# A change to a kernel

A Trainium2 kernel in Tile for eight cores. Each change is traced through the code before it is run; then its result is given, and at the end why.

## The inputs

From the reference program:

~~~python
D_MODEL = 1024
BATCH = 1
SEQ = 512
DEPTH = 2
N_BRANCH = 4
BRANCH_W = 256
SGU_GROUPS = 4
SGU_GD = BRANCH_W // SGU_GROUPS
SGU_CHUNK = 128
ATT_HEADS = 4
ATT_HD = 64
IDX_HEADS = 8
IDX_HD = 64
TOPK_MAX = 256
QBLOCK = 128
ROPE_THETA = 10000.0
MLSTM_HEADS = 4
MLSTM_HD = 64
MLSTM_CHUNK = 128
CONV_WIDTH = 3
D_FF = 4 * D_MODEL
EPS = 1e-6
SPLIT_SIZES = (
    BRANCH_W, BRANCH_W,
    ATT_HEADS * ATT_HD, ATT_HEADS * ATT_HD, ATT_HEADS * ATT_HD,
    IDX_HEADS * IDX_HD, IDX_HD, IDX_HEADS,
    MLSTM_HEADS * MLSTM_HD, MLSTM_HEADS * MLSTM_HD, MLSTM_HEADS * MLSTM_HD, MLSTM_HEADS * MLSTM_HD,
    MLSTM_HEADS, MLSTM_HEADS,
    BRANCH_W, BRANCH_W, BRANCH_W,
    N_BRANCH * D_MODEL,
)
IN_W = sum(SPLIT_SIZES)
kernel_name = "hybrid_gated_parallel_mixers"
_drawn_inputs = setup_float32
def setup_float32(seed: int = 0) -> dict:
    key = jax.random.key(0)
    ks = jax.random.split(key, 20)
    f32 = jnp.float32
    def nrm(k, shape, scale):
        return jax.random.normal(k, shape, f32) * scale
    def gain(k, shape):
        return 1.0 + 0.02 * jax.random.normal(k, shape, f32)
    f_bias = jnp.linspace(3.0, 6.0, MLSTM_HEADS, dtype=f32)[None, :] + 0.1 * jax.random.normal(ks[11], (DEPTH, MLSTM_HEADS), f32)
    return {
        "x": nrm(ks[0], (BATCH, SEQ, D_MODEL), 1.0),
        "ln_mix": gain(ks[1], (DEPTH, D_MODEL)),
        "w_in": nrm(ks[2], (DEPTH, D_MODEL, IN_W), D_MODEL ** -0.5),
        "sgu_norm": gain(ks[3], (DEPTH, BRANCH_W)),
        "sgu_w": nrm(ks[4], (DEPTH, SGU_GROUPS, SGU_CHUNK, SGU_CHUNK), SGU_CHUNK ** -0.5),
        "sgu_b": gain(ks[5], (DEPTH, SGU_GROUPS, SGU_CHUNK)),
        "q_norm": gain(ks[6], (DEPTH, ATT_HD)),
        "k_norm": gain(ks[7], (DEPTH, ATT_HD)),
        "kidx_norm": gain(ks[8], (DEPTH, IDX_HD)),
        "mlstm_i_bias": nrm(ks[10], (DEPTH, MLSTM_HEADS), 0.1),
        "mlstm_f_bias": f_bias,
        "mlstm_norm": gain(ks[12], (DEPTH, MLSTM_HEADS * MLSTM_HD)),
        "conv_w": nrm(ks[13], (DEPTH, CONV_WIDTH, BRANCH_W), CONV_WIDTH ** -0.5),
        "w_branch": nrm(ks[14], (DEPTH, N_BRANCH, BRANCH_W, D_MODEL), BRANCH_W ** -0.5),
        "w_out": nrm(ks[15], (DEPTH, D_MODEL, D_MODEL), D_MODEL ** -0.5),
        "ln_mlp": gain(ks[16], (DEPTH, D_MODEL)),
        "w_up": nrm(ks[17], (DEPTH, D_MODEL, D_FF), D_MODEL ** -0.5),
        "w_down": nrm(ks[18], (DEPTH, D_FF, D_MODEL), D_FF ** -0.5),
    }
def setup_float32(seed=0):
    import zlib
    import numpy as np
    out = dict(_drawn_inputs(seed))
    spreads = {}
    factors = {'sgu_norm': 8.0,
     'sgu_b': 6.31,
     'q_norm': 8.0,
     'k_norm': 8.0,
     'kidx_norm': 6.444,
     'mlstm_i_bias': 8.0,
     'mlstm_norm': 7.934}
    for name, (base, spread) in spreads.items():
        noise = np.random.default_rng([zlib.crc32(name.encode()), seed]).standard_normal(out[name].shape)
        drawn = base * np.exp(spread * noise) if base else spread * noise
        out[name] = __import__('jax').numpy.asarray(drawn.astype(out[name].dtype))
    for name, factor in factors.items():
        out[name] = (out[name] * factor).astype(out[name].dtype)
    return out
def setup_inputs():
    return {k: jnp.asarray(v).astype(jnp.bfloat16) for k, v in setup_float32(0).items()}
~~~

## The kernel

This version passes the check below. Parts that the changes do not touch are left out, as marked.

~~~python
import numpy as np
import concourse.bass as bass
from concourse import mybir
NC8 = 8
F16 = mybir.dt.float16
BF = mybir.dt.bfloat16
F32 = mybir.dt.float32
I16 = mybir.dt.int16
ACT = mybir.ActivationFunctionType
ALU = mybir.AluOpType
AX = mybir.AxisListType
ALL8 = ("core_a", "core_b", "hbm")
GROUPS = [list(range(8))]
EPS = 1e-6
# ... lines 15 to 18 left out
O_AU, O_AV, O_BQ, O_BK, O_BV, O_QI, O_KI, O_WI = 0, 256, 512, 768, 1024, 1280, 1792, 1856
O_CQ, O_CK, O_CV, O_CO, O_CI, O_CF, O_DB, O_DC, O_DX = 1864, 2120, 2376, 2632, 2888, 2892, 2896, 3152, 3408
# ... lines 21 to 32 left out
def _tables():
    import ml_dtypes
    half = 32
    inv = np.float32(10000.0) ** (-np.arange(half, dtype=np.float32) * 2.0 / 64)
    ang = np.arange(512, dtype=np.float32)[:, None] * inv[None, :]
    cos, sin = np.cos(ang), np.sin(ang)
    i64 = np.arange(64)
# ... lines 40 to 47 stand in the diff
        j = np.arange(8)
        f32[c, :, 0:128] = np.eye(128)
        f32[c, :, 128:256] = 1.0
        f32[c, :, 256:264] = np.where(j < c, 0.0, NEG)[None]
# ... lines 52 to 58 left out
        f32[c, :, 306:370] = np.tile(cT, (4, 1))
        f32[c, :, 370:434] = np.tile(np.concatenate([-sT, sT], 0), (2, 1))
        sel = np.zeros((128, 4, 128), np.float32)
        for tt in range(4):
# ... lines 63 to 69 stand in the diff
        f16[c, 0:64, 384:448] = np.concatenate([cos[t], cos[t]], 1)
        f16[c, 0:64, 448:512] = np.concatenate([-sin[t], sin[t]], 1)
        f16[c, :, 512:576] = np.tile(np.eye(64), (2, 1))
        tl = np.tril(np.ones((64, 64)))
# ... lines 74 to 78 left out
        f16[c, 0:64, 704:832] = np.tile(np.eye(64), (1, 2))
        ct, st_ = cos[tok].T, sin[tok].T
# ... lines 81 to 88 left out
        e2 = np.tile(np.eye(64), (1, 2))
# ... lines 90 to 92 left out
def kernel(tc, ins, outs):
    nc = tc.nc
    V, S, G, PE = nc.vector, nc.scalar, nc.gpsimd, nc.tensor
# ... lines 96 to 100 left out
    with contextlib.ExitStack() as st:
        cp = st.enter_context(tc.sbuf_pool(name="const", bufs=1))
        wp = st.enter_context(tc.sbuf_pool(name="wts", bufs=2))
        bp = st.enter_context(tc.sbuf_pool(name="big", bufs=1))
        sp = st.enter_context(tc.sbuf_pool(name="work", bufs=1))
        pb = st.enter_context(tc.psum_pool(name="pbig", bufs=4))
        ps = st.enter_context(tc.psum_pool(name="psml", bufs=4))
        def pbig(shape=(128, 512), dt=F32, name="pbt"):
            return pb.tile(list(shape), dt, name=name, tag="pb")
        def psml(shape, dt=F32, name="pst"):
            return ps.tile(list(shape), dt, name=name, tag="ps")
# ... lines 112 to 116 left out
        c32 = cp.tile([128, t32.shape[2]], F32, name="c32")
        c16 = cp.tile([128, t16.shape[2]], F16, name="c16")
        cbf = cp.tile([128, tbf.shape[2]], BF, name="cbf")
        nc.sync.dma_start(out=cbf[:], in_=dbf[bass.ds(pid, 1)].rearrange("o p f -> (o p) f"))
# ... lines 121 to 139 stand in the diff
        def alloc_w():
            w = {}
            w["w1"] = wp.tile([128, 8, CW], BF, name="w1", bufs=1)
            w["wx"] = wp.tile([128, 8, 584], BF, name="wx", bufs=1)
# ... lines 144 to 152 left out
            w["sg"] = wp.tile([64, 256], BF, name="sg", bufs=1)
# ... lines 154 to 183 left out
        def load_big(l, names, after=None):
# ... lines 185 to 202 left out
        for l in range(2):
            LW.append(alloc_w())
            load_small(l)
            if l == 0:
# ... lines 207 to 215 stand in the diff
                    inc += cc.remote_dma_broadcast_einops(dst, src, remote_sem=recv, **kw)
                cc.wait_inc(recv, inc, acquire=dsts)
                return cc.last_trigger
        AG = dict(repeat="R p f -> S p R f")
# ... lines 220 to 273 left out
            mn = wp.tile([64, 256], F32, name="mnh", bufs=1)
# ... lines 275 to 283 left out
        def perm(ap, tt):
            return ap[:, 128 * tt:128 * tt + 128]
# ... lines 286 to 289 left out
        def send(xg, xcur, nwarm=14):
            X = bp.tile([128, 8, 512], F16, name="X")
            trig = gather((X[:], xg[:], AG))
            xq = bp.tile([128, 512], BF, name="xq")
            S.activation(out=xq[:], in_=xcur[:], func=ACT.Square)
            pst = psml([128, 4])
            for tt in range(4):
                PE.matmul(pst[:, tt:tt + 1], lhsT=perm(xq[:], tt), rhs=onesbf[:], start=True, stop=True)
# ... lines 298 to 304 stand in the diff
            ss = sp.tile([128, 4], F32, name="ss", bufs=2)
# ... lines 306 to 324 stand in the diff
        px = psml([128, 4, 128], BF)
        for t in range(4):
            PE.transpose(px[:, t, :], xin[:, t, :], idbf)
        gx0 = cp.tile([128, 1], F32, name="gx0")
        V.tensor_copy(out=gx0[:], in_=LW[0]["gx"][:, 0:1])
# ... lines 330 to 335 stand in the diff
        R1 = R1i[:].bitcast(F16)
        R2 = bp.tile([64, 9, 256], F16, name="R2")
        G.memset(R1i[:, 0, :], 0)
        G.memset(R2[:, 0, :], 0.0)
        v1 = bp.tile([64, 4, 65], F16, name="v1")
        G.memset(v1[:], 1.0)
        qbd = bp.tile([128, 2, 2, 64], F16, name="qbd")
# ... lines 343 to 350 left out
        st.enter_context(tc.manual_schedule(engines={ET.PE, ET.DVE, ET.Activation}))
        prep(0)
        for l in range(2):
            w = LW[l]
            if l == 0:
                X, sta, trig = send(xg, xs)
                load_big(0, ["w1", "wg"], trig)
            pki = pbig()
            for k in range(8):
                PE.matmul(pki[:], lhsT=w["wki"][:, k, :], rhs=X[:, k, :], start=(k == 0), stop=(k == 7))
            Xo = bp.tile([128, 8, 64], F16, name="Xo")
# ... lines 362 to 370 stand in the diff
            pown = psml([64, 16])
            for k in range(8):
                PE.matmul(pown[:], lhsT=Xo[:, k, :], rhs=w["wsm"][:, k, :], start=(k == 0), stop=(k == 7))
            pqi = psml([128, 4, 64])
# ... lines 375 to 377 left out
            qproj(0)
# ... lines 379 to 398 stand in the diff
            S.copy(out=kid[:], in_=pkd[:])
# ... lines 400 to 405 left out
            V.tensor_tensor(out=qa[:], in0=pqi[:], in1=cosT.unsqueeze(1).broadcast_to([128, 4, 64]), op=ALU.mult)
            pw = psml([128, 8])
            PE.matmul(pw[:], lhsT=dup16, rhs=wi16[:], start=True, stop=True)
# ... lines 409 to 436 stand in the diff
                PE.matmul(pi[:], lhsT=iqbd[:, j].rearrange("p h t -> p (h t)"), rhs=kid[:], start=True, stop=True)
                rl = sp.tile([128, 512], F16, name="rl", bufs=4)
                if j % 2 == 0:
                    S.activation(out=rl[:], in_=pi[:], func=ACT.Relu, scale=rsq[:, 0:1])
# ... lines 441 to 447 stand in the diff
            psc2 = psml([128, 256])
            for j in range(4):
                for s in range(2):
                    PE.matmul(psc2[64 * s:64 * s + 64], lhsT=wsel[:, j, :], rhs=rls[j][:, 256 * s:256 * s + 256], start=(j == 0), stop=(j == 3))
# ... lines 452 to 458 stand in the diff
            PE.transpose(pif[:, 1, :], own[:, 12:16], id32[0:64, 0:64])
            proj(2)
            proj(3)
            scw = sp.tile([128, 256], F32, name="scw")
            m8 = sp.tile([128, 128], F32, name="m8")
            def topk_steps():
# ... lines 465 to 498 stand in the diff
            S.activation(out=wk[:], in_=gl[:], func=ACT.Exp, bias=nmc[:, 0:1])
# ... lines 500 to 568 stand in the diff
            pk = psml([128, 4, 64], F16)
            for j in (2, 3, 0, 1):
                PE.transpose(pk[:, j, :], qkr[:, 2 * j:2 * j + 2, :].rearrange("p h d -> p (h d)"), id16[0:64, 0:64])
# ... lines 572 to 708 stand in the diff
            guT = sp.tile([128, 2, 64], F16, name="guT")
            S.copy(out=guT[:], in_=pgu[:])
            pzc = psml([128, 2, 64])
            for a in range(2):
                for k in range(3):
                    PE.matmul(pzc[:, a, :], lhsT=w["cwd"][:, a, k, :], rhs=zT[:, a, k:k + 64], start=(k == 0), stop=(k == 2))
            pm = psml([128, 2, 64])
            for g in range(4):
                o = pm[64 * (g % 2):64 * (g % 2) + 64, g // 2, :]
# ... lines 718 to 735 stand in the diff
            mm_ = sp.tile([64, 128], F32, name="mm_")
# ... lines 737 to 745 left out
            YB = sp.tile([128, 2, 64], F16, name="YB")
# ... lines 747 to 774 left out
            for j in range(2):
                po = psml([128, 128])
                for tt in range(4):
                    PE.matmul(po[:], lhsT=Vr[:, tt, 128 * j:128 * j + 128], rhs=PTs[j][:, tt, :], start=(tt == 0), stop=(tt == 3))
# ... lines 779 to 785 stand in the diff
            Ms = bp.tile([128, 512], F16, name="Ms")
            MA = bp.tile([128, 8, 512], F16, name="MA", tag="g8", bufs=3)
# ... lines 788 to 799 left out
            trig = gather((MA[:], Ms[:], AG))
# ... lines 801 to 811 left out
            X2, sta2, trig = send(xg, x1)
# ... lines 813 to 817 left out
            for f in range(4):
                pu = pbig()
                for k in range(8):
# ... lines 821 to 827 stand in the diff
                S.activation(out=U[:, f, :], in_=ur[:], func=ACT.Square)
            DS = bp.tile([128, 8, 512], BF, name="DS", tag="g8", bufs=3)
# ... lines 830 to 846 left out
            if l == 0:
# ... lines 848 to 851 left out
                X, sta, trig = send(xg, xs)
# ... lines 853 to 859 left out
        V.tensor_copy(out=os_[:], in_=pot[:].rearrange("p t c -> p (t c)"))
# ... lines 861 to 865 left out
~~~

## The check

Each version is built for the chip and then run in the instruction-level simulator with its race detector on. The run must end, and the outputs must be finite and agree with the reference within bounds. A version can fail by a data race, a semaphore race, a deadlock, NaN or inf, wrong values, a read of memory that it has not written, or a refusal by the build. The simulator fills memory that was never written with NaN and refuses most reads of bytes that still belong to an earlier tile. Tile gives a tile its slot at its first write; tiles of one tag take their slots in the order in which the code first writes them, while other ready work may be reordered; a deadlock over slots is found when the kernel is built. The race detector takes semaphore waits and drains, with what follows from them, as order. Queue order serves between TensorE's matmuls and transposes, except in the row-tile case below; on another engine it does not order a compute instruction's write after an earlier compute instruction's read, whatever the distance. It also counts as data races, when nothing orders them, two engines on one PSUM bank and 32-partition quadrant, reads included; two matmuls from different row tiles of one tiling mode into one bank and quadrant; and two Pool instructions in which different Q7 cores both read or both write the same 16 partitions, the cores being counted from each operand's start partition. A wait on an engine's compute instruction covers its earlier compute instructions. Most reads of SBUF or PSUM bytes last written under another tensor's name are refused, padding included.

## Change 1, to the kernel above

~~~diff
--- before.py
+++ after.py
@@ -40,8 +40,8 @@
     i128 = np.arange(128)
     pos = np.arange(512)
     tok = 64 * ((pos % 128) // 16) + 16 * (pos // 128) + pos % 16
-    f32 = np.zeros((8, 128, 128 + 128 + 48 + 2 + 128 + 512), np.float32)
-    f16 = np.zeros((8, 128, 128 * 4 + 64 + 128 + 128 + 512), np.float32)
+    f32 = np.zeros((8, 128, 128 + 128 + 48 + 2 + 128), np.float32)
+    f16 = np.zeros((8, 128, 128 * 4 + 64 + 128 + 128 + 512 + 512), np.float32)
     bias = np.zeros((8, 128, 256 + 256 + 128 + 256), np.float32)
     for c in range(8):
         t = 64 * c + i64
@@ -63,7 +63,7 @@
             for jj in range(16):
                 sel[16 * c + jj, tt, 16 * tt + jj] = 1
                 sel[16 * c + jj, tt, 64 + 16 * tt + jj] = 1
-        f32[c, :, 434:946] = sel.reshape(128, 512)
+        f16[c, :, 1344:1856] = sel.reshape(128, 512)
         f16[c, :, 0:128] = np.eye(128)
         f16[c, :, 128:256] = np.tile(np.eye(64), (2, 2))
         f16[c, i128 ^ 32, 256 + i128] = 1
@@ -121,19 +121,23 @@
         id32, ones32 = c32[:, 0:128], c32[:, 128:256]
         jneg, jflag, seg = c32[:, 256:264], c32[:, 264:272], c32[:, 272:304]
         cosT, sinT = c32[:, 306:370], c32[:, 370:434]
-        sel32 = c32[:, 434:946].rearrange("p (t r) -> p t r", t=4)
         id16, fold16, swap16 = c16[:, 0:128], c16[:, 128:256], c16[:, 256:384]
         cosd, sind = c16[0:64, 384:448], c16[0:64, 448:512]
         row16 = c16[:, 512:576]
         sgmask = c16[0:64, 576:704]
         dup16 = c16[0:64, 704:832]
         cs16 = c16[:, 832:1344]
+        sel16 = c16[:, 1344:1856].rearrange("p (t r) -> p t r", t=4)
         cbias, mbias, idbf = cbf[:, 0:256], cbf[0:64, 256:512], cbf[:, 512:640]
         msel = cbf[:, 640:896].rearrange("p (s r) -> p s r", s=2)
         onesbf = cp.tile([128, 1], BF, name="onesbf")
         V.memset(onesbf[:], 1.0)
         mhalf = cp.tile([128, 16], F32, name="mhalf")
         G.memset(mhalf[:], -0.5)
+        ones128 = cp.tile([128, 128], F16, name="ones128")
+        V.memset(ones128[:], 1.0)
+        ones128 = ones128[:]
+        oh = cp.tile([4, 4, 64], F32, name="oh")
         ones16 = cp.tile([1, 64], BF, name="ones16")
         V.memset(ones16[:], 1.0)
         LW = []
@@ -207,9 +211,9 @@
                 nc.sync.dma_start(out=c32[:], in_=d32[bass.ds(pid, 1)].rearrange("o p f -> (o p) f"))
                 nc.sync.dma_start(out=c16[:], in_=d16[bass.ds(pid, 1)].rearrange("o p f -> (o p) f"))
                 load_big(0, ["wx"])
-        def gather(*items):
+        def gather(*items, stream=None):
             dsts = [it[0] for it in items]
-            with tc.collective(replica_groups=GROUPS, shared_outs=dsts, sems=1) as cc:
+            with tc.collective(replica_groups=GROUPS, shared_outs=dsts, sems=1, stream=stream) as cc:
                 (recv,) = cc.sems
                 inc = 0
                 for dst, src, kw in items:
@@ -298,7 +302,7 @@
             sts = sp.tile([128, 4], F32, name="sts", bufs=2)
             V.tensor_copy(out=sts[:], in_=pst[:])
             sta = sp.tile([128, 8, 4], F32, name="sta", bufs=2)
-            gather((sta[:], sts[:], AG))
+            gather((sta[:], sts[:], AG), stream="st")
             warm(nwarm)
             return X, sta, trig
         def stats(sta):
@@ -306,19 +310,24 @@
             V.tensor_reduce(out=ss[:], in_=sta[:].rearrange("p r t -> p t r"), axis=AX.X, op=ALU.add)
             ms = sp.tile([128, 4], F32, name="ms", bufs=2)
             V.tensor_scalar(out=ms[:], in0=ss[:], scalar1=1.0 / 1024, scalar2=EPS, op0=ALU.mult, op1=ALU.add)
-            return ms, rsqrt(ms[:], [128, 4], "rs", bufs=2)
-        def mkdiag(eng, vals):
-            dg = sp.tile([128, 4, 128], F32, name="dg", tag="dg", bufs=2)
-            eng.tensor_tensor(out=dg[:], in0=id32.unsqueeze(1).broadcast_to([128, 4, 128]),
-                              in1=vals.unsqueeze(2).broadcast_to([128, 4, 128]), op=ALU.mult)
+            rs = rsqrt(ms[:], [128, 4], "rs", bufs=2)
+            return ms, rs
+        def to16(a, shape, name):
+            r = sp.tile(shape, F16, name=name, bufs=2)
+            V.tensor_copy(out=r[:], in_=a)
+            return r
+        def mkdiag(vals):
+            dg = sp.tile([128, 4, 128], F16, name="dg", bufs=2)
+            V.tensor_tensor(out=dg[:], in0=id16.unsqueeze(1).broadcast_to([128, 4, 128]),
+                            in1=vals.unsqueeze(2).broadcast_to([128, 4, 128]), op=ALU.mult)
             return dg
         def rowmm(dg, pool=None):
             pr = (pool or pbig)([128, 512])
             for tt in range(4):
-                PE.matmul(perm(pr[:], tt), lhsT=ones32, rhs=dg[:, tt, :], start=True, stop=True)
+                PE.matmul(perm(pr[:], tt), lhsT=ones128, rhs=dg[:, tt, :], start=True, stop=True)
             return pr
-        def rsqrt(ms, shape, name, bufs=1):
-            r = sp.tile(shape, F32, name=name, bufs=bufs)
+        def rsqrt(ms, shape, name, bufs=1, dt=F32):
+            r = sp.tile(shape, dt, name=name, bufs=bufs)
             G.tensor_tensor(out=r[:], in0=ms, in1=mhalf[0:shape[0], 0:shape[1]], op=ALU.pow)
             return r
         xs = bp.tile([128, 512], F32, name="xs", tag="xsn")
@@ -330,6 +339,7 @@
         xg = bp.tile([128, 512], F16, name="xg", tag="xg")
         V.tensor_scalar(out=xg[:], in0=px[:].rearrange("p t c -> p (t c)"), scalar1=gx0[:, 0:1], scalar2=None, op0=ALU.mult)
         V.tensor_copy(out=xs[:], in_=px[:].rearrange("p t c -> p (t c)"))
+        G.tensor_copy(out=oh[:], in_=id32[0:4, 0:4].unsqueeze(2).broadcast_to([4, 4, 64]))
         M1i = bp.tile([128, 150], I16, name="M1")
         M1 = M1i[:].bitcast(F16)
         R1i = bp.tile([128, 9, 150], I16, name="R1")
@@ -362,9 +372,10 @@
             V.tensor_copy(out=Xo[:].rearrange("p k (t o j) -> p (k t) o j", t=4, o=1),
                           in_=X[:].rearrange("p k (t s j) -> p (k t) s j", t=4, s=8)[:, :, bass.ds(pidv, 1), :])
             ms, rs = stats(sta)
+            rs16 = to16(rs[:], [128, 4], "rs16")
             vm = sp.tile([128, 4], F32, name="vm")
             V.tensor_scalar(out=vm[:], in0=ms[:], scalar1=EPS, scalar2=None, op0=ALU.mult)
-            sqk = sp.tile([64, 512], F32, name="sqk", tag="t2k", bufs=3)
+            sqk = sp.tile([64, 512], BF, name="sqk")
             S.activation(out=sqk[:], in_=pki[0:64, :], func=ACT.Square)
             kit = sp.tile([128, 512], F16, name="kit")
             V.tensor_tensor(out=kit[:], in0=pki[:], in1=w["csg"][:], op=ALU.mult)
@@ -379,20 +390,19 @@
             qproj(1)
             prs = psml([128, 1])
             for tt in range(4):
-                PE.matmul(prs[:], lhsT=sel32[:, tt, :], rhs=rs[:, tt:tt + 1], start=(tt == 0), stop=(tt == 3))
+                PE.matmul(prs[:], lhsT=sel16[:, tt, :], rhs=rs16[:, tt:tt + 1], start=(tt == 0), stop=(tt == 3))
             pv = psml([128, 4])
             for tt in range(4):
-                PE.matmul(pv[:, tt:tt + 1], lhsT=perm(sqk[:], tt), rhs=ones32[0:64, 0:1], start=True, stop=True)
+                PE.matmul(pv[:, tt:tt + 1], lhsT=perm(sqk[:], tt), rhs=onesbf[0:64], start=True, stop=True)
             V.scalar_tensor_tensor(out=vm[:], in0=pv[:], scalar=1.0 / 64, in1=vm[:], op0=ALU.mult, op1=ALU.add)
-            rk = rsqrt(vm[:], [128, 4], "rk")
-            dgk = mkdiag(G, rk[:])
+            rk = rsqrt(vm[:], [128, 4], "rk", dt=F16)
             rsq = sp.tile([128, 1], F32, name="rsq")
             V.tensor_copy(out=rsq[:], in_=prs[:])
             own = sp.tile([64, 16], F32, name="own")
             V.tensor_scalar(out=own[:], in0=pown[:], scalar1=rsq[0:64, 0:1], scalar2=None, op0=ALU.mult)
             wi16 = sp.tile([64, 8], F16, name="wi16")
             V.tensor_copy(out=wi16[:], in_=own[:, 0:8])
-            dgr = mkdiag(V, rs[:])
+            dgr = mkdiag(rs16[:])
             pkd = pbig()
             PE.matmul(pkd[:], lhsT=fold16, rhs=kit[:], start=True, stop=True)
             kid = sp.tile([128, 512], F16, name="kid")
@@ -409,28 +419,34 @@
             prb = rowmm(dgr)
             psw = psml([128, 4, 64])
             PE.matmul(psw[:].rearrange("p j t -> p (j t)"), lhsT=swap16, rhs=qiF[:].rearrange("p j t -> p (j t)"), start=True, stop=True)
-            wcol = sp.tile([128, 4], F32, name="wcol")
+            wcol = sp.tile([128, 4], F16, name="wcol")
             pwv = pw[:].rearrange("p (j h) -> p j h", h=2)
             V.tensor_copy(out=wcol[0:64], in_=pwv[0:64, :, 0])
             V.tensor_copy(out=wcol[64:128], in_=pwv[64:128, :, 1])
             V.tensor_tensor(out=qb[:], in0=psw[:], in1=sinT.unsqueeze(1).broadcast_to([128, 4, 64]), op=ALU.mult)
             V.tensor_tensor(out=iqbd[0:64, :, 0, :], in0=qa[0:64], in1=qb[0:64], op=ALU.add)
             V.tensor_tensor(out=iqbd[64:128, :, 1, :], in0=qa[64:128], in1=qb[64:128], op=ALU.add)
+            dgk = mkdiag(rk[:])
             wsel = sp.tile([128, 4, 64], F16, name="wsel")
-            G.tensor_tensor(out=wsel[:], in0=row16.unsqueeze(1).broadcast_to([128, 4, 64]),
+            V.tensor_tensor(out=wsel[:], in0=row16.unsqueeze(1).broadcast_to([128, 4, 64]),
                             in1=wcol[:].unsqueeze(2).broadcast_to([128, 4, 64]), op=ALU.mult)
             Rb = bp.tile([128, 512], F16, name="Rb")
             S.copy(out=Rb[:], in_=prb[:])
             Psend = bp.tile([128, 4, CW], F16, name="Psend", tag="s4")
-            def proj(tt):
-                pp = pbig()
-                for k in range(8):
+            pps = {}
+            def proj(tt, k0=0, k1=8):
+                if k0 == 0:
+                    pps[tt] = pbig()
+                pp = pps[tt]
+                for k in range(k0, k1):
                     PE.matmul(pp[:, 0:CW], lhsT=perm(X[:, k, :], tt), rhs=w["w1"][:, k, :], start=(k == 0), stop=(k == 7))
+                if k1 < 8:
+                    return
                 S.activation(out=Psend[:, tt, :], in_=pp[:, 0:CW], func=ACT.Copy, scale=rs[:, tt:tt + 1])
             H = bp.tile([128, 8, 512], F16, name="H", tag="g8", bufs=3)
             def hmul(i):
                 V.tensor_tensor(out=H[:, 2 * i:2 * i + 2], in0=X[:, 2 * i:2 * i + 2], in1=Rb[:].unsqueeze(1).broadcast_to([128, 2, 512]), op=ALU.mult)
-            hmul(0)
+            proj(0, 0, 4)
             rls = []
             for j in range(4):
                 pi = pbig()
@@ -441,7 +457,8 @@
                 else:
                     V.tensor_scalar(out=rl[:], in0=pi[:], scalar1=0.0, scalar2=rsq[:, 0:1], op0=ALU.max, op1=ALU.mult)
                 rls.append(rl)
-            prk = rowmm(dgk)
+            prk = rowmm(dgk, psml)
+            proj(0, 4, 8)
             RK = sp.tile([128, 256], F32, name="RK")
             S.copy(out=RK[0:64], in_=prk[0:64, 0:256])
             S.copy(out=RK[64:128], in_=prk[64:128, 256:512])
@@ -452,7 +469,6 @@
             sc = sp.tile([128, 256], F32, name="sc")
             V.tensor_tensor(out=sc[:], in0=psc2[:], in1=RK[:], op=ALU.mult)
             V.tensor_tensor(out=sc[:], in0=sc[:], in1=cbias, op=ALU.add)
-            proj(0)
             proj(1)
             pif = psml([4, 2, 64])
             PE.transpose(pif[:, 0, :], own[:, 8:12], id32[0:64, 0:64])
@@ -465,34 +481,43 @@
                 for r in range(16):
                     cur = sc if r == 0 else scw
                     V.max(out=m8[:, 8 * r:8 * r + 8], in_=cur[:])
+                    yield
                     if r < 15:
                         V.match_replace(out=scw[:], in_to_replace=m8[:, 8 * r:8 * r + 8], in_values=cur[:], imm_value=REPL)
-                    yield
+                        yield
             tk = topk_steps()
-            def rounds(n):
+            def T(n=1):
                 for _ in range(n):
                     next(tk, None)
-            rounds(1)
+            T()
             ir = sp.tile([4, 64], F32, name="ir")
             fr = sp.tile([4, 64], F32, name="fr")
             V.tensor_scalar(out=fr[:], in0=pif[:, 1, :], scalar1=w["ifb32"][:, 1:2], scalar2=None, op0=ALU.add)
+            T()
             na = sp.tile([4, 64], F32, name="na")
             V.scalar_tensor_tensor(out=na[:], in0=fr[:], scalar=-1.0, in1=fr[:], op0=ALU.mult, op1=ALU.min)
             ea = sp.tile([4, 64], F32, name="ea")
             S.activation(out=ea[:], in_=na[:], func=ACT.Exp)
             la = sp.tile([4, 64], F32, name="la")
             S.activation(out=la[:], in_=ea[:], func=ACT.Ln, bias=1.0)
+            T()
             V.tensor_scalar(out=ir[:], in0=pif[:, 0, :], scalar1=w["ifb32"][:, 0:1], scalar2=None, op0=ALU.add)
+            hmul(0)
+            T()
             hmul(1)
-            rounds(2)
+            T(2)
             lf = sp.tile([4, 64], F32, name="lf")
             V.scalar_tensor_tensor(out=lf[:], in0=fr[:], scalar=0.0, in1=la[:], op0=ALU.min, op1=ALU.subtract)
+            T()
             bb = sp.tile([4, 64], F32, name="bb")
             V.tensor_tensor_scan(out=bb[:], data0=ones32[0:4, 0:64], data1=lf[:], initial=0.0, op0=ALU.mult, op1=ALU.add)
+            T()
             gl = sp.tile([4, 64], F32, name="gl")
             V.tensor_tensor(out=gl[:], in0=ir[:], in1=bb[:], op=ALU.subtract)
+            T()
             cm = sp.tile([4, 64], F32, name="cm")
             V.tensor_tensor_scan(out=cm[:], data0=ones32[0:4, 0:64], data1=gl[:], initial=-1e38, op0=ALU.mult, op1=ALU.max)
+            T()
             nmc = sp.tile([4, 1], F32, name="nmc")
             V.tensor_scalar(out=nmc[:], in0=cm[:, 63:64], scalar1=-1.0, scalar2=None, op0=ALU.mult)
             wk = sp.tile([4, 64], F32, name="wk")
@@ -500,69 +525,94 @@
             dd = sp.tile([4, 8], F32, name="dd")
             V.tensor_scalar(out=dd[:, 0:4], in0=id32[0:4, 0:4], scalar1=bb[:, 63:64], scalar2=None, op0=ALU.mult)
             V.tensor_scalar(out=dd[:, 4:8], in0=id32[0:4, 0:4], scalar1=cm[:, 63:64], scalar2=None, op0=ALU.mult)
+            T()
             hmul(2)
-            rounds(1)
+            T()
             pwk = psml([64, 4])
             PE.transpose(pwk[:], wk[:], id32[0:4, 0:4])
-            wkt = sp.tile([64, 4], F32, name="wkt")
+            wkt = sp.tile([64, 4], F16, name="wkt")
             V.tensor_copy(out=wkt[:], in_=pwk[:])
             psc = psml([128, 8])
             PE.matmul(psc[:], lhsT=ones32[0:4, :], rhs=dd[:], start=True, stop=True)
+            T()
             V.tensor_copy(out=M1i[:, 130:146].bitcast(F32), in_=psc[:])
             hmul(3)
+            T()
             Q = bp.tile([64, NBR], F16, name="Q")
             trig = gather((Q[:].rearrange("p (r f) -> p r f", r=8), Psend[:], dict(rearrange="R (S j) t f -> S (t j) R f")))
             load_big(l, ["wb", "wo"], trig)
             Vr = bp.tile([128, 4, 256], F16, name="Vr")
-            gather((Vr[:], Q[:, O_BV:O_BV + 256], dict(repeat="R (t j) c -> S (R j) t c", sizes=dict(t=4, j=16))))
+            gather((Vr[:], Q[:, O_BV:O_BV + 256], dict(repeat="R (t j) c -> S (R j) t c", sizes=dict(t=4, j=16))), stream="v")
             if l == 0:
                 prep2(0)
             TG = bp.tile([128, 4, 512], F16, name="TG")
+            pgs = {}
             def gate(i):
                 pg = pbig()
+                pgs[i] = pg
                 for k in range(8):
                     PE.matmul(pg[:], lhsT=w["wg"][:, k, i, :], rhs=H[:, k, :], start=(k == 0), stop=(k == 7))
-                S.activation(out=TG[:, i, :], in_=pg[:], func=ACT.Tanh, scale=0.5)
-            gate(0)
-            rounds(2)
+            def gact(i):
+                S.activation(out=TG[:, i, :], in_=pgs[i][:], func=ACT.Tanh, scale=0.5)
+            S.copy(out=v1[:, :, 0:64], in_=Q[:, O_CV:O_CV + 256].rearrange("p (h d) -> p h d", h=4))
             qk2 = sp.tile([64, 512], F32, name="qk2", tag="t2k", bufs=3)
             S.activation(out=qk2[:], in_=Q[:, O_BQ:O_BQ + 512], func=ACT.Square)
             kw = sp.tile([64, 4, 64], F16, name="kw")
-            G.tensor_tensor(out=kw[:], in0=Q[:, O_CK:O_CK + 256].rearrange("p (h d) -> p h d", h=4),
+            V.tensor_tensor(out=kw[:], in0=Q[:, O_CK:O_CK + 256].rearrange("p (h d) -> p h d", h=4),
                             in1=wkt[:].unsqueeze(2).broadcast_to([64, 4, 64]), op=ALU.mult)
-            S.copy(out=v1[:, :, 0:64], in_=Q[:, O_CV:O_CV + 256].rearrange("p (h d) -> p h d", h=4))
             pdT = psml([128, 6, 64], F16)
             for j in range(6):
                 PE.transpose(pdT[:, j, :], Q[:, O_DB + 128 * j:O_DB + 128 * j + 128], id16[0:64, 0:64])
+            pst = psml([128, 2, 2, 65])
+            for j in range(2):
+                PE.matmul(pst[:, j].rearrange("p a b -> p (a b)"), lhsT=kw[:, 2 * j:2 * j + 2, :].rearrange("p h d -> p (h d)"),
+                          rhs=v1[:, 2 * j:2 * j + 2, :].rearrange("p h d -> p (h d)"), start=True, stop=True)
             qks = Q[:, O_BQ:O_BQ + 512].rearrange("p (a h d) -> p a h d", a=2, h=4)
             ra = sp.tile([64, 2, 4, 64], F16, name="ra")
             rb = sp.tile([64, 2, 4, 64], F16, name="rb")
             V.tensor_tensor(out=ra[:], in0=qks, in1=w["cqg"][:].unsqueeze(2).broadcast_to([64, 2, 4, 64]), op=ALU.mult)
-            nst = sp.tile([64, 8], F32, name="nst")
-            V.tensor_reduce(out=nst[:], in_=qk2[:].rearrange("p (h d) -> p h d", h=8), axis=AX.X, op=ALU.add)
-            nms = sp.tile([64, 8], F32, name="nms")
-            V.tensor_scalar(out=nms[:], in0=nst[:], scalar1=1.0 / 64, scalar2=EPS, op0=ALU.mult, op1=ALU.add)
-            nrs = rsqrt(nms[:], [64, 8], "nrs")
             dT = sp.tile([128, 6, 64], F16, name="dT")
             S.copy(out=dT[:], in_=pdT[:])
-            pst = psml([128, 2, 2, 65])
-            for j in range(2):
-                PE.matmul(pst[:, j].rearrange("p a b -> p (a b)"), lhsT=kw[:, 2 * j:2 * j + 2, :].rearrange("p h d -> p (h d)"),
-                          rhs=v1[:, 2 * j:2 * j + 2, :].rearrange("p h d -> p (h d)"), start=True, stop=True)
+            M1s = M1[:, 0:130].rearrange("p (a e) -> p a e", a=2)
+            S.copy(out=M1s[0:64], in_=pst[0:64, :, 0, :])
+            S.copy(out=M1s[64:128], in_=pst[64:128, :, 1, :])
             for h in range(2):
                 V.tensor_tensor(out=rb[:, :, :, 32 * h:32 * h + 32], in0=qks[:, :, :, 32 - 32 * h:64 - 32 * h],
                                 in1=w["sqg"][:, :, 32 * h:32 * h + 32].unsqueeze(2).broadcast_to([64, 2, 4, 32]), op=ALU.mult)
-            V.tensor_tensor(out=ra[:], in0=ra[:], in1=rb[:], op=ALU.add)
+            nst = sp.tile([64, 8], F32, name="nst")
+            V.tensor_reduce(out=nst[:], in_=qk2[:].rearrange("p (h d) -> p h d", h=8), axis=AX.X, op=ALU.add)
+            T()
+            nms = sp.tile([64, 8], F32, name="nms")
+            V.tensor_scalar(out=nms[:], in0=nst[:], scalar1=1.0 / 64, scalar2=EPS, op0=ALU.mult, op1=ALU.add)
+            nrs = rsqrt(nms[:], [64, 8], "nrs", dt=F16)
             zT = sp.tile([128, 2, 66], F16, name="zT")
             V.tensor_tensor(out=zT[:, :, 2:66], in0=dT[:, 2:4], in1=dT[:, 4:6], op=ALU.mult)
+            T()
             V.tensor_copy(out=M1[:, 146:150].rearrange("p (a e) -> p a e", a=2), in_=zT[:, :, 64:66])
-            M1s = M1[:, 0:130].rearrange("p (a e) -> p a e", a=2)
-            S.copy(out=M1s[0:64], in_=pst[0:64, :, 0, :])
-            S.copy(out=M1s[64:128], in_=pst[64:128, :, 1, :])
-            trig = gather((R1i[:, 1:9, :], M1i[:], AG))
+            V.tensor_tensor(out=ra[:], in0=ra[:], in1=rb[:], op=ALU.add)
+            trig = gather((R1i[:, 1:9, :], M1i[:], AG), stream="m")
             load_big(l, ["wu", "wd"], trig)
-            rounds(1)
-            gate(1)
+            gate(0)
+            pcq = psml([128, 4, 64], F16)
+            for j in range(2):
+                PE.transpose(pcq[:, j, :], Q[:, O_CQ + 128 * j:O_CQ + 128 * j + 128], id16[0:64, 0:64])
+                PE.transpose(pcq[:, 2 + j, :], Q[:, O_CK + 128 * j:O_CK + 128 * j + 128], id16[0:64, 0:64])
+            gx2 = sp.tile([64, 512], F32, name="gx2", tag="t2k", bufs=3)
+            c0 = 0.7978845608028654
+            S.activation(out=gx2[:], in_=Q[:, 0:512], func=ACT.Square, scale=(0.044715 * c0) ** 0.5)
+            cqT = sp.tile([128, 4, 64], F16, name="cqT")
+            S.activation(out=cqT[:, 0:2], in_=pcq[:, 0:2], func=ACT.Copy, scale=0.125)
+            S.copy(out=cqT[:, 2:4], in_=pcq[:, 2:4])
+            S.copy(out=qbd[0:64, :, 0, :], in_=cqT[0:64, 0:2])
+            S.copy(out=qbd[64:128, :, 1, :], in_=cqT[64:128, 0:2])
+            to = sp.tile([64, 256], F32, name="to", tag="t1k", bufs=4)
+            S.activation(out=to[:], in_=Q[:, O_CO:O_CO + 256], func=ACT.Tanh, scale=0.5)
+            T()
+            gin = sp.tile([64, 512], F32, name="gin", tag="t2k", bufs=3)
+            V.scalar_tensor_tensor(out=gin[:], in0=gx2[:], scalar=c0, in1=Q[:, 0:512], op0=ALU.add, op1=ALU.mult)
+            gth = sp.tile([64, 512], F16, name="gth")
+            S.activation(out=gth[:], in_=gin[:], func=ACT.Tanh)
+            T()
             qkr = sp.tile([64, 8, 64], F16, name="qkr")
             V.tensor_tensor(out=qkr[:], in0=ra[:].rearrange("p a h d -> p (a h) d"),
                             in1=nrs[:].unsqueeze(2).broadcast_to([64, 8, 64]), op=ALU.mult)
@@ -572,137 +622,127 @@
             Mk = sp.tile([128, 128], F16, name="Mk")
             S.copy(out=Mk[:], in_=pk[:, 2:4, :].rearrange("p a t -> p (a t)"))
             kTa = bp.tile([128, 8, 128], F16, name="kTa")
-            gather((kTa[:], Mk[:], AG))
+            gather((kTa[:], Mk[:], AG), stream="k")
             S.copy(out=aqbd[0:64, :, 0, :], in_=pk[0:64, 0:2])
             S.copy(out=aqbd[64:128, :, 1, :], in_=pk[64:128, 0:2])
-            gx2 = sp.tile([64, 512], F32, name="gx2", tag="t2k", bufs=3)
-            S.activation(out=gx2[:], in_=Q[:, 0:512], func=ACT.Square)
-            gin = sp.tile([64, 512], F32, name="gin", tag="t2k", bufs=3)
-            c0 = 0.7978845608028654
-            G.tensor_scalar(out=gin[:], in0=gx2[:], scalar1=0.044715 * c0, scalar2=c0, op0=ALU.mult, op1=ALU.add)
-            G.tensor_tensor(out=gin[:], in0=gin[:], in1=Q[:, 0:512], op=ALU.mult)
-            pcq = psml([128, 4, 64], F16)
+            gact(0)
+            pS = psml([64, 2, 128])
             for j in range(2):
-                PE.transpose(pcq[:, j, :], Q[:, O_CQ + 128 * j:O_CQ + 128 * j + 128], id16[0:64, 0:64])
-                PE.transpose(pcq[:, 2 + j, :], Q[:, O_CK + 128 * j:O_CK + 128 * j + 128], id16[0:64, 0:64])
-            cqT = sp.tile([128, 4, 64], F16, name="cqT")
-            S.activation(out=cqT[:, 0:2], in_=pcq[:, 0:2], func=ACT.Copy, scale=0.125)
-            S.copy(out=cqT[:, 2:4], in_=pcq[:, 2:4])
-            gth = sp.tile([64, 512], F16, name="gth")
-            S.activation(out=gth[:], in_=gin[:], func=ACT.Tanh)
-            to = sp.tile([64, 256], F32, name="to", tag="t1k", bufs=4)
-            S.activation(out=to[:], in_=Q[:, O_CO:O_CO + 256], func=ACT.Tanh, scale=0.5)
-            so = sp.tile([64, 256], F32, name="so", tag="t1k", bufs=4)
-            G.tensor_scalar(out=to[:], in0=to[:], scalar1=1.0, scalar2=0.0, op0=ALU.add, op1=ALU.add)
-            G.tensor_tensor(out=so[:], in0=to[:], in1=w["mnh"][:], op=ALU.mult)
-            gate(2)
-            rounds(1)
+                PE.matmul(pS[:, j, :], lhsT=cqT[:, 2 + j, :], rhs=qbd[:, j].rearrange("p a t -> p (a t)"), start=True, stop=True)
+            gate(1)
+            gact(1)
+            T()
+            ge = sp.tile([64, 512], F16, name="ge")
+            V.scalar_tensor_tensor(out=ge[:], in0=gth[:], scalar=1.0, in1=Q[:, 0:512], op0=ALU.add, op1=ALU.mult)
+            junk = sp.tile([64, 256], F32, name="junk", tag="t1k", bufs=4)
+            vms = sp.tile([64, 2], F32, name="vms")
+            S.activation(out=junk[:], in_=ge[:, 256:512], func=ACT.Square, accum_out=vms[:, 0:1])
             sc8 = R1i[:, 1:9, 130:146].bitcast(F32).rearrange("p r (k h) -> p k h r", k=2)
             be = sp.tile([128, 4, 8], F32, name="be")
             V.tensor_copy(out=be[:], in_=sc8[:, 0])
+            T()
             bi = sp.tile([128, 32], F32, name="bi")
             V.tensor_tensor_scan(out=bi[:], data0=seg, data1=be[:].rearrange("p h r -> p (h r)"), initial=0.0, op0=ALU.mult, op1=ALU.add)
+            T()
             bs = sp.tile([128, 4, 8], F32, name="bs")
             V.tensor_tensor(out=bs[:], in0=bi[:].rearrange("p (h r) -> p h r", h=4), in1=be[:], op=ALU.subtract)
+            V.tensor_tensor(out=be[:], in0=be[:], in1=jflag.unsqueeze(1).broadcast_to([128, 4, 8]), op=ALU.mult)
             tj = sp.tile([128, 4, 8], F32, name="tj")
             V.tensor_tensor(out=tj[:], in0=sc8[:, 1], in1=bs[:], op=ALU.subtract)
+            bsum = sp.tile([128, 4], F32, name="bsum")
+            V.tensor_reduce(out=bsum[:], in_=be[:], axis=AX.X, op=ALU.add)
             V.tensor_tensor(out=tj[:], in0=tj[:], in1=jneg.unsqueeze(1).broadcast_to([128, 4, 8]), op=ALU.add)
+            V.tensor_scalar(out=vms[:, 1:2], in0=vms[:, 0:1], scalar1=1.0 / 256, scalar2=4 * EPS, op0=ALU.mult, op1=ALU.add)
+            vrs = rsqrt(vms[:, 1:2], [64, 1], "vrs")
             gp = sp.tile([128, 4], F32, name="gp")
             V.tensor_reduce(out=gp[:], in_=tj[:], axis=AX.X, op=ALU.max)
+            T()
             V.tensor_scalar(out=gp[:], in0=gp[:], scalar1=0.0, scalar2=None, op0=ALU.max)
+            T()
             V.tensor_tensor(out=tj[:], in0=tj[:], in1=gp[:].unsqueeze(2).broadcast_to([128, 4, 8]), op=ALU.subtract)
             e2 = sp.tile([128, 8, 2], F16, name="e2")
             tjv = tj[:].rearrange("p (a b) r -> p r a b", b=2)
             S.activation(out=e2[0:64], in_=tjv[0:64, :, :, 0], func=ACT.Exp)
             S.activation(out=e2[64:128], in_=tjv[64:128, :, :, 1], func=ACT.Exp)
-            V.tensor_tensor(out=be[:], in0=be[:], in1=jflag.unsqueeze(1).broadcast_to([128, 4, 8]), op=ALU.mult)
-            bsum = sp.tile([128, 4], F32, name="bsum")
-            V.tensor_reduce(out=bsum[:], in_=be[:], axis=AX.X, op=ALU.add)
             mp = sp.tile([4, 4], F32, name="mp")
             V.tensor_tensor(out=mp[:], in0=bsum[0:4], in1=gp[0:4], op=ALU.add)
+            T()
             V.tensor_tensor(out=mp[:], in0=mp[:], in1=id32[0:4, 0:4], op=ALU.mult)
             mp4 = sp.tile([4, 1], F32, name="mp4")
+            T()
             V.tensor_reduce(out=mp4[:], in_=mp[:], axis=AX.X, op=ALU.add)
+            ct = sp.tile([128, 8, 2, 65], F16, name="ct")
+            V.tensor_tensor(out=ct[:], in0=R1[:, 1:9, 0:130].rearrange("p r (a e) -> p r a e", a=2),
+                            in1=e2[:].unsqueeze(3).broadcast_to([128, 8, 2, 65]), op=ALU.mult)
             G_ = sp.tile([4, 64], F32, name="G_")
             V.tensor_scalar(out=G_[:], in0=cm[:], scalar1=mp4[:, 0:1], scalar2=-1.0, op0=ALU.max, op1=ALU.mult)
             wie = sp.tile([4, 2, 64], F32, name="wie")
             S.activation(out=wie[:, 0, :], in_=G_[:], func=ACT.Exp, bias=mp4[:, 0:1])
+            T()
             mt = sp.tile([4, 64], F32, name="mt")
             V.tensor_tensor(out=mt[:], in0=G_[:], in1=bb[:], op=ALU.subtract)
             S.activation(out=wie[:, 1, :], in_=mt[:], func=ACT.Exp)
-            gd = sp.tile([4, 4, 64], F32, name="gd")
-            oh = sp.tile([4, 4, 64], F32, name="oh")
-            idb = id32[0:4, 0:4].unsqueeze(2).broadcast_to([4, 4, 64])
-            G.tensor_tensor(out=gd[:], in0=idb, in1=G_[:].unsqueeze(1).broadcast_to([4, 4, 64]), op=ALU.mult)
-            G.tensor_copy(out=oh[:], in_=idb)
-            ct = sp.tile([128, 8, 2, 65], F16, name="ct")
-            V.tensor_tensor(out=ct[:], in0=R1[:, 1:9, 0:130].rearrange("p r (a e) -> p r a e", a=2),
-                            in1=e2[:].unsqueeze(3).broadcast_to([128, 8, 2, 65]), op=ALU.mult)
-            G.tensor_copy(out=qbd[0:64, :, 0, :], in_=cqT[0:64, 0:2])
-            G.tensor_copy(out=qbd[64:128, :, 1, :], in_=cqT[64:128, 0:2])
-            ge = sp.tile([64, 512], F16, name="ge")
-            V.scalar_tensor_tensor(out=ge[:], in0=gth[:], scalar=1.0, in1=Q[:, 0:512], op0=ALU.add, op1=ALU.mult)
-            junk = sp.tile([64, 256], F32, name="junk", tag="t1k", bufs=4)
-            vms = sp.tile([64, 2], F32, name="vms")
-            S.activation(out=junk[:], in_=ge[:, 256:512], func=ACT.Square, accum_out=vms[:, 0:1])
-            G.tensor_scalar(out=vms[:, 1:2], in0=vms[:, 0:1], scalar1=1.0 / 256, scalar2=4 * EPS, op0=ALU.mult, op1=ALU.add)
-            vrs = rsqrt(vms[:, 1:2], [64, 1], "vrs")
+            pe_ = pbig([64, 256])
+            PE.matmul(pe_[:], lhsT=idbf[0:64, 0:64], rhs=mbias, start=True, stop=False)
+            PE.matmul(pe_[:], lhsT=gl[:], rhs=oh[:].rearrange("p a t -> p (a t)"), start=False, stop=False)
+            for h in range(4):
+                PE.matmul(pe_[:, 64 * h:64 * h + 64], lhsT=oh[:, h, :], rhs=G_[:], start=False, stop=(h == 3))
+            E_ = sp.tile([64, 256], F32, name="E_")
+            S.activation(out=E_[:], in_=pe_[:], func=ACT.Exp)
+            pcs = psml([128, 2, 65])
+            for r in range(8):
+                PE.matmul(pcs[:].rearrange("p a e -> p (a e)"), lhsT=id16, rhs=ct[:, r].rearrange("p a e -> p (a e)"), start=(r == 0), stop=(r == 7))
             pwi = psml([64, 2, 4])
             for a in range(2):
                 PE.transpose(pwi[:, a, :], wie[:, a, :], id32[0:4, 0:4])
-            pcs = psml([128, 2, 65])
-            for r in range(8):
-                PE.matmul(pcs[:].rearrange("p a e -> p (a e)"), lhsT=id16, rhs=ct[:, r].rearrange("p a e -> p (a e)"), start=(r == 0), stop=(r == 7))
             S.copy(out=cbd[0:64, :, 0, :], in_=pcs[0:64])
             S.copy(out=cbd[64:128, :, 1, :], in_=pcs[64:128])
-            pS = psml([64, 2, 128])
-            for j in range(2):
-                PE.matmul(pS[:, j, :], lhsT=cqT[:, 2 + j, :], rhs=qbd[:, j].rearrange("p a t -> p (a t)"), start=True, stop=True)
-            pe_ = pbig([64, 256])
-            PE.matmul(pe_[:], lhsT=idbf[0:64, 0:64], rhs=mbias, start=True, stop=False)
-            PE.matmul(pe_[:], lhsT=ones32[0:4, 0:64], rhs=gd[:].rearrange("p a t -> p (a t)"), start=False, stop=False)
-            PE.matmul(pe_[:], lhsT=gl[:], rhs=oh[:].rearrange("p a t -> p (a t)"), start=False, stop=True)
-            E_ = sp.tile([64, 256], F32, name="E_")
-            S.activation(out=E_[:], in_=pe_[:], func=ACT.Exp)
-            rounds(2)
-            wt = sp.tile([64, 2, 4], F32, name="wt")
-            V.tensor_copy(out=wt[:], in_=pwi[:])
+            so = sp.tile([64, 256], F32, name="so", tag="t1k", bufs=4)
+            V.scalar_tensor_tensor(out=so[:], in0=to[:], scalar=1.0, in1=w["mnh"][:], op0=ALU.add, op1=ALU.mult)
+            M2 = sp.tile([64, 256], F16, name="M2")
+            V.scalar_tensor_tensor(out=M2[:], in0=ge[:, 256:512], scalar=vrs[:, 0:1], in1=w["sg"][:], op0=ALU.mult, op1=ALU.mult)
+            gather((R2[:, 1:9, :], M2[:], AG), stream="s")
+            T()
             At = sp.tile([64, 4, 64], F16, name="At")
             V.tensor_tensor(out=At[:].rearrange("p h t -> p (h t)"), in0=pS[:].rearrange("p a t -> p (a t)"), in1=E_[:], op=ALU.mult)
+            pia = psml([64, 4, 65])
+            for h in range(4):
+                PE.matmul(pia[:, h, :], lhsT=At[:, h, :], rhs=v1[:, h, :], start=True, stop=True)
             pin = psml([64, 4, 65])
             for j in range(2):
                 PE.matmul(pin[:, 2 * j:2 * j + 2].rearrange("p a e -> p (a e)"), lhsT=cqT[:, j, :], rhs=cbd[:, j].rearrange("p a e -> p (a e)"), start=True, stop=True)
+            gate(2)
+            gact(2)
+            wt = sp.tile([64, 2, 4], F32, name="wt")
+            V.tensor_copy(out=wt[:], in_=pwi[:])
             tot = sp.tile([64, 4, 65], F32, name="tot")
             V.tensor_tensor(out=tot[:], in0=pin[:], in1=wt[:, 0, :].unsqueeze(2).broadcast_to([64, 4, 65]), op=ALU.mult)
-            pia = psml([64, 4, 65])
-            for h in range(4):
-                PE.matmul(pia[:, h, :], lhsT=At[:, h, :], rhs=v1[:, h, :], start=True, stop=True)
-            M2 = sp.tile([64, 256], F16, name="M2")
-            V.scalar_tensor_tensor(out=M2[:], in0=ge[:, 256:512], scalar=vrs[:, 0:1], in1=w["sg"][:], op0=ALU.mult, op1=ALU.mult)
-            gather((R2[:, 1:9, :], M2[:], AG))
-            gate(3)
+            T()
             V.tensor_tensor(out=tot[:], in0=pia[:], in1=tot[:], op=ALU.add)
-            rounds(1)
+            T()
             den = sp.tile([64, 4], F32, name="den")
             V.scalar_tensor_tensor(out=den[:], in0=tot[:, :, 64], scalar=-1.0, in1=tot[:, :, 64], op0=ALU.mult, op1=ALU.max)
+            T()
             V.tensor_tensor(out=den[:], in0=den[:], in1=wt[:, 1, :], op=ALU.max)
             rec = sp.tile([64, 4], F32, name="rec")
+            T()
             V.reciprocal(out=rec[:], in_=den[:])
+            T()
             hc = sp.tile([64, 4, 64], F32, name="hc", tag="t1k", bufs=4)
             V.tensor_tensor(out=hc[:], in0=tot[:, :, 0:64], in1=rec[:].unsqueeze(2).broadcast_to([64, 4, 64]), op=ALU.mult)
             hq = sp.tile([64, 4, 64], F32, name="hq", tag="t1k", bufs=4)
             S.activation(out=hq[:], in_=hc[:], func=ACT.Square)
-            rounds(2)
-            hm = sp.tile([64, 4], F32, name="hm")
-            V.tensor_reduce(out=hm[:], in_=hq[:], axis=AX.X, op=ALU.add)
-            V.tensor_scalar(out=hm[:], in0=hm[:], scalar1=1.0 / 64, scalar2=EPS, op0=ALU.mult, op1=ALU.add)
-            hr = rsqrt(hm[:], [64, 4], "hr")
-            hs = sp.tile([64, 4, 64], F32, name="hs", tag="t1k", bufs=4)
-            G.tensor_tensor(out=hs[:], in0=hc[:], in1=so[:].rearrange("p (h d) -> p h d", h=4), op=ALU.mult)
             YS = bp.tile([128, 6, 64], F16, name="YS")
             prev = sp.tile([64, 256], F16, name="prev")
             V.tensor_copy(out=zT[:, :, 0:2].unsqueeze(1), in_=R1[:, bass.ds(pidv, 1), 146:150].rearrange("p o (a e) -> p o a e", a=2))
             V.tensor_copy(out=prev[:].unsqueeze(1), in_=R2[:, bass.ds(pidv, 1), :])
+            hs = sp.tile([64, 4, 64], F32, name="hs", tag="t1k", bufs=4)
+            V.tensor_tensor(out=hs[:], in0=hc[:], in1=so[:].rearrange("p (h d) -> p h d", h=4), op=ALU.mult)
+            hm = sp.tile([64, 4], F32, name="hm")
+            V.tensor_reduce(out=hm[:], in_=hq[:], axis=AX.X, op=ALU.add)
+            T()
+            V.tensor_scalar(out=hm[:], in0=hm[:], scalar1=1.0 / 64, scalar2=EPS, op0=ALU.mult, op1=ALU.add)
+            hr = rsqrt(hm[:], [64, 4], "hr")
             pgu = psml([128, 2, 64], F16)
             for j in range(2):
                 PE.transpose(pgu[:, j, :], ge[:, 128 * j:128 * j + 128], id16[0:64, 0:64])
@@ -718,18 +758,20 @@
                 PE.matmul(o, lhsT=prev[:, 64 * g:64 * g + 64], rhs=w["wT"][:, 0, g, :], start=True, stop=False)
                 PE.matmul(o, lhsT=M2[:, 64 * g:64 * g + 64], rhs=w["wT"][:, 1, g, :], start=False, stop=False)
                 PE.matmul(o, lhsT=ones16[:], rhs=w["sb"][:, g, :], start=False, stop=True)
-            rounds(1)
+            gate(3)
+            T(2)
+            V.tensor_tensor(out=YS[:, 4:6], in0=pzc[:], in1=dT[:, 0:2], op=ALU.mult)
+            V.tensor_tensor(out=YS[:, 0:2], in0=pm[:], in1=guT[:], op=ALU.mult)
             yc = sp.tile([64, 256], F16, name="yc")
             V.tensor_tensor(out=yc[:].rearrange("p (h d) -> p h d", h=4), in0=hs[:], in1=hr[:].unsqueeze(2).broadcast_to([64, 4, 64]), op=ALU.mult)
-            V.tensor_tensor(out=YS[:, 0:2], in0=pm[:], in1=guT[:], op=ALU.mult)
-            V.tensor_tensor(out=YS[:, 4:6], in0=pzc[:], in1=dT[:, 0:2], op=ALU.mult)
             pyc = psml([128, 2, 64], F16)
             for j in range(2):
                 PE.transpose(pyc[:, j, :], yc[:, 128 * j:128 * j + 128], id16[0:64, 0:64])
             S.copy(out=YS[:, 2:4], in_=pyc[:])
             YA = bp.tile([128, 8, 384], F16, name="YA", tag="g8", bufs=3)
             gather((YA[:], YS[:].rearrange("p a t -> p (a t)"), AG))
-            rounds(16)
+            gact(3)
+            T(40)
             mB = sp.tile([64, 128], F32, name="mB")
             V.tensor_copy(out=mB[:, 0:127], in_=m8[64:128, 0:127][:, ::-1])
             V.tensor_copy(out=mB[:, 127:128], in_=m8[64:128, 127:128])
@@ -779,7 +821,7 @@
                 S.copy(out=YB[0:64, j, :], in_=po[0:64, 0:64])
                 V.tensor_copy(out=YB[64:128, j, :], in_=po[64:128, 64:128])
             YBA = bp.tile([128, 8, 128], F16, name="YBA")
-            gather((YBA[:], YB[:].rearrange("p a t -> p (a t)"), AG))
+            gather((YBA[:], YB[:].rearrange("p a t -> p (a t)"), AG), stream="b")
             YAv = YA[:].rearrange("p r (a t j) -> p a t r j", a=6, t=4)
             YBv = YBA[:].rearrange("p r (a t j) -> p a t r j", a=2, t=4)
             mm = bp.tile([128, 4, 512], F16, name="mm", tag="s4")
@@ -821,7 +863,7 @@
                     PE.matmul(pu[:], lhsT=w["wu"][:, k, 128 * f:128 * f + 128], rhs=X2[:, k, :], start=(k == 0), stop=(k == 7))
                 if f == 0:
                     ms2, rs2 = stats(sta2)
-                    pr2 = rowmm(mkdiag(V, rs2[:]), psml)
+                    pr2 = rowmm(mkdiag(to16(rs2[:], [128, 4], "rs16")[:]), psml)
                     S.copy(out=R2b[:], in_=pr2[:])
                 ur = sp.tile([128, 512], F32, name="ur", tag="f2k", bufs=2)
                 V.scalar_tensor_tensor(out=ur[:], in0=pu[:], scalar=0.0, in1=R2b[:], op0=ALU.max, op1=ALU.mult)
~~~

### Trace

1. Hunks in order.
- Tables: `f32` loses 512 columns, `f16` gains 512; `sel` moves to f16 columns 1344:1856.
- Constants: `sel16`, `ones128` (F16) and `oh` ([4,4,64], pool `const`).
- `gather` takes `stream`, used as "st", "v", "m", "k", "s", "b".
- `mkdiag`/`rowmm` become F16; `to16` is new; `rsqrt` takes `dt`.
- `sqk` becomes BF under its own name; `rs16` feeds `prs`; `rk`, `wcol`, `wkt`, `nrs` become F16.
- `proj(0)` is split around the `pi` matmuls; `prk` moves from tag pb to ps; the `hmul(0)` call moves later.
- Top-k yields after each instruction; `T` replaces `rounds`.
- `gate` splits into `gate` and `gact`. The branch code is reordered, with many Pool instructions moved to Vector or Activation; `gd` goes.

2. Table widths. f32: 128+128+48+2+128 = 434; the last slice is 370:434. f16: 512+64+128+128+512+512 = 1856; `sel16` takes 1344:1856, exactly 512, viewed as 4×128. `cs16` ends at 1344. The tiles follow `t32.shape[2]` and `t16.shape[2]`. No overlap.

3. Who writes the new names? `ones128` is memset before the loop. `oh` is written by `G.tensor_copy(out=oh[:], in_=id32[0:4, 0:4]...)` after the DMA of `c32` in the l == 0 setup, and before `manual_schedule`. Its bytes sit in a bufs=1 const slot under one name and nothing rewrites them. `rs16` is written by `to16` before `prs`.

4. Operand rules. `prs` is F16 by F16; `pv` is BF `sqk` by BF `onesbf[0:64]`, K = 64 on both; `rowmm` is F16 by F16. `mkdiag` reads `id16` (np.eye(128)) and F16 values. The last call passes `to16(...)[:]`, an access pattern. The Vector replacements with two SBUF inputs (`dgk`, `kw`, `wsel`, `gin`, `so`, `hs`) start both at partition 0, so the quadrant hang that the Trainium skill describes under VectorE does not arise. No Pool instruction touches PSUM: `rsqrt` reads `vm`, `nms`, `ms`, `hm`, `vms`, all SBUF.

5. Does the `pb` tag deadlock with `proj(0)` open? First writes run `pki`, `pkd`, `prb`, `pp0`, `pi0`, `pi1`, `pi2`, `pi3`. There are four slots. `pp0` is held until `proj(0, 4, 8)`, which PE runs after `pi3`. `pki` is released by `sqk` and `kit`, `pkd` by `kid`, `prb` by the copy to `Rb`, so `pi0` to `pi2` take those. `pi3` needs a fourth. A strict ring would hand it `pp0`'s slot and lock, but slots come from a free pool, and `pi0` is freed by its Relu, which waits only on `pi0` and `rsq`. So `pi3` gets a slot. Then `pp0` finishes in its own bank: k = 0..3 with start at 0, k = 4..7 with stop at 7. Other banks' starts do not clear its bits.

6. Tag `ps`, four slots. `pown`, `pqi`, `prs`, `pv` stand together; Vector frees `pv` (`vm`), `prs` (`rsq`) and `pown` (`own`) before anything that needs `pw`. `prk` as [128,512] F32 is 2048 bytes, one bank, released by the two `RK` copies; `psc2` and `pif` find slots. Later, `pS` is held until `At` while `pcs`, `pwi` and then `pia` come: `pia` depends on `At`, which frees `pS`, and `pcs` is freed by the `cbd` copies. `pwi` goes with `wt`, `pin` and `pia` with `tot`. `pgu`, `pzc`, `pm`, `pyc` make four after that. No cycle.

7. Cross-engine order with PE, Vector and Activation fixed.
- PE: `pdT`, `pst` (needs `kw`, `v1`), `gate(0)`, `pcq`, `pk` (needs `qkr`), `pS` (needs `qbd`), `gate(1)`, `pe_`, `pcs`, `pwi`, `pia`, `pin`, `gate(2)`.
- Activation: `v1`, `qk2`, `dT`, `M1s`, `gx2`, `cqT`, `qbd`, `to`, `gth`, `Mk`, `aqbd`, `gact(0)`, `gact(1)`, `junk`, the exponentials, `E_`, `cbd`, `gact(2)`.
- Vector: `kw`, `ra`, `rb`, `nst`, `zT`, `gin`, `qkr`, `ge`, the scans, `ct`, `G_`, `mt`, `so`, `M2`, `At`, `wt`, `tot`.

Every edge points forward: `gin` needs `gx2`, `gth` needs `gin`, `qkr` needs Pool's `nrs`, `pe_` needs `G_`, `E_` needs `pe_`, `At` needs `E_`. All four `hmul` calls precede `gate(0)`. `gate(3)` holds a `pb` slot until `gact(3)`, with no printed `pbig` between. Closed.

8. Top-k count. For r = 0..14 there are two yields, for r = 15 one: 31 instructions. `T(40)` alone exceeds 31, and `next(tk, None)` absorbs the surplus. So m8[:, 120:128] is written before `mB` reads it. `cur` and `scw` alternate as before; hmul interleaving touches neither.

9. Algebra. `gx2` is 0.044715·c0·x²; `gin` is (gx2 + c0)·x, the same polynomial. `so` is (to+1)·mnh. In `pe_`, `lhsT=oh[:, h, :]` is ones on row h, so the product is G_[h,t] on column block h, equal to the removed `ones32`×`gd`. The first matmul, `mbias` over all 256 columns, has start=True; all later ones accumulate onto those bits. Row starts are all partition 0.

10. In-place `be`. `bs` reads the unscaled `be`, then `be` is multiplied by `jflag`, then `bsum` reduces it. `bi` was read earlier. The order is right. The second column of `vms` is now written by Vector after Activation's accumulator output to column 0, on which it depends.

11. Tags. `t1k` (4): `to`, `junk`, `so`, `hc`, `hq`, `hs`; `to` dies at `so` and `junk` at once, so `hq` and `hs` have slots. `t2k` (3) printed: `qk2`, `gx2`, `gin`. `dg` (2): `dgr`, `dgk`, then the `sta2` one, each consumed by `rowmm`. `g8` order still puts H before YA.

12. Streams. Does `Vr` on "v" lose its order after Q's arrival? Its source is Q, and `cc.wait_inc(recv, inc, acquire=dsts)` acquires Q, the same line that protects every engine's read of Q. Each collective asks for one sem (`sems=1`). How the builder treats `stream` is in unprinted code; nothing printed conflicts.

13. Precision and space. F16 `rk`, `rs16`, `nrs` carry about 2^-11 relative error, next to operands already F16; BF squares average over 64 terms. Ranges are near 1 and `wk` is at most 1, so no overflow. Near ties in top-k are a small risk. Space falls: `c32` by 2 KiB and `dg` by 2 KiB outweigh the additions.

14. No fault follows from the printed lines. The riskiest place is `pi3` with `pp0` open, closed by the Relu that releases `pi0` to the free pool; after it come the stream keyword and top-k rounding. The forecast is a pass.

Verdict before the run: it passes the check (chance of passing: 77 in 100).

### Result

The version passed the check.

## Why change 1 passed

A near version read memory that it had not written, or went out of bounds:

~~~text
concourse.bass_interp.WorkerFailure: Worker process crashed during simulation: 1 (exit code 1), 2 (exit code 1), 3 (exit code 1), 4 (exit code 1), 6 (exit code 1), 7 (exit code 1), 8 (exit code 1)
Worker 1 raised RuntimeError: Attempt to read data for sbuf tensor c32_121 (id: 7) accessed memory that's uninitialized
(The other workers' errors are in this exception's `raised`, and on stderr.)
~~~

From that version to this one:

~~~diff
--- before.py
+++ after.py
@@ -139,5 +139,4 @@
         ones128 = ones128[:]
         oh = cp.tile([4, 4, 64], F32, name="oh")
-        G.tensor_copy(out=oh[:], in_=id32[0:4, 0:4].unsqueeze(2).broadcast_to([4, 4, 64]))
         ones16 = cp.tile([1, 64], BF, name="ones16")
         V.memset(ones16[:], 1.0)
@@ -341,4 +340,5 @@
         V.tensor_scalar(out=xg[:], in0=px[:].rearrange("p t c -> p (t c)"), scalar1=gx0[:, 0:1], scalar2=None, op0=ALU.mult)
         V.tensor_copy(out=xs[:], in_=px[:].rearrange("p t c -> p (t c)"))
+        G.tensor_copy(out=oh[:], in_=id32[0:4, 0:4].unsqueeze(2).broadcast_to([4, 4, 64]))
         M1i = bp.tile([128, 150], I16, name="M1")
         M1 = M1i[:].bitcast(F16)
~~~

The place that could break most easily is the new constant `oh`, built by a Pool copy whose source is `id32`, a view of `c32`. `c32` has no contents until `nc.sync.dma_start(out=c32[:], in_=d32[bass.ds(pid, 1)]...)`, which stands after the weight allocation, in the setup of the first layer.

In this version `G.tensor_copy(out=oh[:], in_=id32[0:4, 0:4]...)` is written after `V.tensor_copy(out=xs[:], ...)`, hence after that DMA in program order. The dependency is then a read after a write, and the copy waits for the DMA.

The near version put the same copy directly under `oh = cp.tile([4, 4, 64], F32, name="oh")`, ahead of the DMA. Dependencies are tracked from earlier accesses in the traced order, so a read traced before the DMA has no writer to wait for. Its run stopped with "Attempt to read data for sbuf tensor c32_121 (id: 7) accessed memory that's uninitialized". The only difference between the two versions is the place of this one line.

The rule comes from the code's order and the message. The readers of `oh`, the `pe_` matmuls, come much later and see finished bytes.

On a chip. No chip run of this version is shown, and a pass in the simulator leaves that open.

The trace in hindsight. The forecast was right. Step 3 decided it: it named the DMA of `c32` and placed the `oh` copy after it. Step 14 ranked `pi3` as riskiest instead; the pass settles that slot doubt. Step 10's "on which it depends" is sound for column 1 of `vms`, and step 4's "start both at partition 0" holds by the printed slices for the six named. Step 6's "while `pcs`, `pwi` and then `pia` come" counts `pS`, `pcs`, `pwi`, `pia`: four, which fits. Step 2's 434 and 1856 and step 8's 31 recount correctly. One wording is false: step 8's "`cur` and `scw` alternate", because by `cur = sc if r == 0 else scw` the rounds after the first all work in place on `scw`; the count and the conclusion stand. Step 12 rested on unseen `stream` code; the run settles that it builds and runs in the simulator, and step 13's rounding stayed within bounds.

To carry over. When a constant is precomputed from a table loaded by DMA, check that the computing line is written after the `dma_start` that fills the table, not merely after the tile and its views are declared.
